# A change to a kernel

A Trainium2 kernel in Tile for eight cores. Each change is traced through the code before it is run; then its result is given, and at the end why.

## The inputs

From the reference program:

~~~python
D_MODEL = 1024
BATCH = 1
SEQ = 1024
DEPTH = 1
CHUNK = 64
Q_BLOCK = 128
A_HEADS = 8
A_HEAD_DIM = 64
A_WIDTH = A_HEADS * A_HEAD_DIM
IDX_HEADS = 8
IDX_DIM = 64
TOPK_MAX = 256
REL_BUCKETS = 32
REL_MAX_DIST = 128
B_WIDTH = 512
CONV_K = 31
PLE_DIM = 256
EPS = 1e-6
IN_SIZES = (A_WIDTH, A_WIDTH, A_WIDTH, A_WIDTH,
            IDX_HEADS * IDX_DIM, IDX_DIM, IDX_HEADS,
            2 * B_WIDTH, B_WIDTH,
            D_MODEL, D_MODEL)
IN_WIDTH = 4 * A_WIDTH + IDX_HEADS * IDX_DIM + IDX_DIM + IDX_HEADS + 3 * B_WIDTH + 2 * D_MODEL
kernel_name = "hybrid_dsa_conformer_gated_block"
_first_inputs = setup_float32
_narrow_inputs = setup_float32
~~~

The reference program's inputs, by name, type and shape, before any split over the cores:

~~~text
x: bfloat16 [1, 1024, 1024]
p: bfloat16 [1, 1, 1024, 256]
norm_in_g: bfloat16 [1, 1024]
w_in: bfloat16 [1, 1024, 6216]
conv_w: bfloat16 [1, 31, 1, 512]
conv_b: bfloat16 [1, 512]
conv_ln_g: bfloat16 [1, 512]
conv_ln_b: bfloat16 [1, 512]
w_branch_a: bfloat16 [1, 512, 1024]
w_branch_b: bfloat16 [1, 512, 1024]
w_out: bfloat16 [1, 1024, 1024]
ple_norm_g: bfloat16 [1, 1024]
w_ple_gate: bfloat16 [1, 1024, 1024]
w_ple_proj: bfloat16 [1, 256, 1024]
rel_bias: bfloat16 [32, 8]
final_norm_g: bfloat16 [1024]
~~~

## The kernel

This version passes the check below.

~~~python
import numpy as np
import ml_dtypes
import concourse.bass as bass
from concourse import mybir
ALL = ("core_a", "core_b", "hbm")
BF = mybir.dt.bfloat16
FH = mybir.dt.float16
F32 = mybir.dt.float32
ACTF = mybir.ActivationFunctionType
ALU = mybir.AluOpType
AX = mybir.AxisListType
GROUPS = [list(range(8))]
BIG = 1.0e30
NT = 16
TOPK = 256.0
def input_shard_spec():
    return {"x": (None, ALL, None), "p": (None, None, ALL, None)}
def _bucket_onehot():
    import math
    rel = np.arange(384) - 255
    half, max_exact = 16, 8
    base = np.where(rel > 0, half, 0)
    n = np.abs(rel)
    nf = np.maximum(n, 1).astype(np.float32)
    large = max_exact + (
        np.log(nf / np.float32(max_exact)).astype(np.float32)
        / np.float32(math.log(128 / max_exact))
        * np.float32(half - max_exact)
    ).astype(np.int32)
    large = np.minimum(large, half - 1)
    b = base + np.where(n < max_exact, n, large)
    oh = np.zeros((32, 384), np.float32)
    oh[b, np.arange(384)] = 1.0
    oh[15] -= 1.0
    return oh.astype(ml_dtypes.bfloat16)
def kernel(tc, ins, outs):
    nc = tc.nc
    x, p, w_in = ins["x"], ins["p"], ins["w_in"]
    out = outs[0]
    V, S, G, T, Q = nc.vector, nc.scalar, nc.gpsimd, nc.tensor, nc.sync
    bf = lambda a: np.ascontiguousarray(a.astype(ml_dtypes.bfloat16))
    c_onehot = nc.inline_tensor(_bucket_onehot(), name="c_onehot")
    c_mask = nc.inline_tensor(
        bf(np.where(np.arange(1792) < 896, -BIG, 0.0)[None, :]), name="c_mask")
    pw2 = (1.0 + 2.0**-12) * (2.0 ** -np.arange(1, NT + 2))
    c_pow2 = nc.inline_tensor(np.tile(pw2.astype(np.float32), (128, 1)), name="c_pow2")
    koh = np.zeros((4, 8, 1024), np.float16)
    for h in range(8):
        koh[h % 4, h, :] = 1.0
    c_koh = nc.inline_tensor(koh, name="c_koh")
    with (
        tc.sbuf_pool(name="c", bufs=1) as C,
        tc.psum_pool(name="ps", bufs=4) as PS,
        tc.psum_pool(name="pb", bufs=2) as PB,
        tc.psum_pool(name="pa", bufs=1) as PA,
        tc.tile_pool(name="dr", bufs=1, space=bass.MemoryType.DRAM) as DR,
    ):
        def ps(shape, dt=F32):
            return PS.tile(shape, dt, name="psf", tag="psf")
        def pb_(shape, dt=F32):
            return PB.tile(shape, dt, name="psb", tag="psb")
        xo = C.tile([128, 1024], BF, name="xo")
        Q.dma_start(out=xo[:], in_=x[0, :, :])
        pid = nc.sync.partition_id()
        pidv = nc.vector.partition_id()
        pida = nc.scalar.partition_id()
        g8 = C.tile([8, 128], BF, name="g8")
        Q.dma_start(out=g8[:], in_=ins["norm_in_g"][0, :].rearrange("(k p) -> k p", p=128))
        w_kw = C.tile([128, 8, 72], BF, name="w_kw")
        kp = lambda ap: ap.rearrange("(k p) c -> p k c", p=128)
        Q.dma_start(out=w_kw[:], in_=kp(w_in[0, :, 2560:2632]))
        kT = C.tile([68, 8, 1024], FH, name="kT")
        onehot = C.tile([32, 384], BF, name="onehot")
        Q.dma_start(out=onehot[:], in_=c_onehot[:, :])
        rb = C.tile([32, 8], BF, name="rb")
        Q.dma_start(out=rb[:], in_=ins["rel_bias"][:, :])
        Q.dma_start(out=kT[64:68, :, :], in_=c_koh[:, :, :])
        cw = C.tile([33, 128], BF, name="cw")
        G.memset(cw[:], 0.0)
        for b in range(2):
            Q.dma_start(out=cw[1 - b : 32 - b, b * 64 : b * 64 + 64], in_=ins["conv_w"][0, :, 0, bass.ds(pid * 64, 64)])
            Q.dma_start(out=cw[32:33, b * 64 : b * 64 + 64], in_=ins["conv_b"][0:1, bass.ds(pid * 64, 64)])
        w_qi = C.tile([128, 8, 512], BF, name="w_qi", tag="w_qi")
        Q.dma_start(out=w_qi[:], in_=kp(w_in[0, :, 2048:2560]))
        def shard(dst, c0, n):
            Q.dma_start(out=dst, in_=kp(w_in[0, :, bass.ds(pid * n + c0, n)]))
        w_kv = C.tile([128, 8, 128], BF, name="w_kv")
        shard(w_kv[:, :, 0:64], 512, 64)
        shard(w_kv[:, :, 64:128], 1024, 64)
        maskb = C.tile([128, 1024], BF, name="maskb")
        Q.dma_start(out=maskb[:, 0:896], in_=c_mask[0:1, bass.ds(pid * 128, 896)].to_broadcast([128, 896]))
        pow2 = C.tile([128, NT + 1], F32, name="pow2")
        Q.dma_start(out=pow2[:], in_=c_pow2[:, :])
        dum = C.tile([128, 512], FH, name="dum")
        G.memset(dum[:], 0.0)
        mhalf = C.tile([128, 1], F32, name="mhalf")
        V.memset(mhalf[:], -0.5)
        ones = C.tile([128, 128], BF, name="ones")
        V.memset(ones[:], 1.0)
        ident = C.tile([128, 128], BF, name="ident")
        G.affine_select(ident[:], ones[:], pattern=[[-1, 128]], compare_op=ALU.is_equal, fill=0.0,
                        base=0, channel_multiplier=1)
        identh = C.tile([128, 128], FH, name="identh")
        V.tensor_copy(identh[:], ident[:])
        flip = C.tile([128, 128], BF, name="flip")
        G.affine_select(flip[:], ones[:], pattern=[[1, 128]], compare_op=ALU.is_equal, fill=0.0,
                        base=-127, channel_multiplier=1)
        ident4 = C.tile([128, 4, 128], BF, name="ident4")
        V.tensor_copy(ident4[:], ident[:].unsqueeze(1).to_broadcast([128, 4, 128]))
        V.memset(maskb[:, 896:1024], 0.0)
        V.memset(maskb[0:64, 960:1024], -BIG)
        acc = PA.tile([128, 1024], F32, name="acc", tag="acc")
        for _ in range(8):
            T.matmul(acc[:, 0:512], dum[:, 0:128], dum[:], start=True, stop=True)
        kix2 = C.tile([64, 16, 128], FH, name="kix2")
        hTall = C.tile([128, 8, 8, 128], FH, name="hTall")
        vv = C.tile([128, 8, 8, 66], FH, name="vv")
        crecv = C.tile([128, 8, 64], FH, name="crecv")
        grecv = C.tile([128, 8, 384], FH, name="grecv")
        cc_cm = tc.collective(
            replica_groups=GROUPS,
            shared_outs=[kix2[:], hTall[:], kT[0:64], vv[:], crecv[:], grecv[:]], sems=6)
        cc = cc_cm.__enter__()
        junk = C.tile([128, 1024], BF, name="junk")
        junka = C.tile([128, 1024], BF, name="junka")
        ss2 = C.tile([128, 2], F32, name="ss2")
        S.activation(junka[:, 0:512], xo[:, 0:512], ACTF.Square, accum_out=ss2[:, 0:1])
        V.tensor_tensor_reduce(junk[:, 512:1024], xo[:, 512:1024], xo[:, 512:1024], 1.0, 0.0,
                               ALU.mult, ALU.add, ss2[:, 1:2])
        ms = C.tile([128, 1], F32, name="ms")
        V.tensor_tensor(ms[:], ss2[:, 0:1], ss2[:, 1:2], ALU.add)
        V.tensor_scalar(ms[:], ms[:], 1.0 / 1024, 1e-6, ALU.mult, ALU.add)
        r_o = C.tile([128, 1], F32, name="r_o")
        G.tensor_tensor(r_o[:], ms[:], mhalf[:], ALU.pow)
        gT = C.tile([128, 8], F32, name="gT")
        pg = ps([128, 8], BF)
        T.transpose(pg[:], g8[:], ident[0:8, 0:8])
        S.copy(gT[:], pg[:])
        hn = C.tile([128, 1024], FH, name="hn")
        hT = C.tile([128, 8, 128], FH, name="hT")
        for half in range(2):
            sl = slice(half * 512, half * 512 + 512)
            V.tensor_scalar(hn[:, sl], xo[:, sl], r_o[:], None, ALU.mult)
            pt = ps([128, 4, 128], FH)
            for k in range(4):
                kk = half * 4 + k
                T.transpose(pt[:, k, :], hn[:, kk * 128 : kk * 128 + 128], identh[:])
            if half == 0:
                V.tensor_tensor(hT[:, 0:4, :], pt[:], gT[:, 0:4].unsqueeze(2).to_broadcast([128, 4, 128]), ALU.mult)
            else:
                for k in range(4):
                    S.mul(hT[:, 4 + k, :], pt[:, k, :], gT[:, 4 + k : 5 + k])
        for _ in range(2):
            T.matmul(acc[:, 0:512], hT[:, 0, :], dum[:], start=True, stop=True)
        pk = ps([64, 128])
        for k in range(8):
            T.matmul(pk[:], w_kw[:, k, 0:64], hT[:, k, :], start=(k == 0), stop=(k == 7))
        kix_my = C.tile([64, 128], FH, name="kix_my")
        V.tensor_copy(kix_my[:], pk[:])
        for d in range(2):
            with tc.high_priority():
                cc.remote_dma_broadcast_einops(kix2[:, d * 8 : d * 8 + 8, :], kix_my[:], remote_sem=cc.sems[0],
                                               repeat="R p f -> S p R f")
        cc.wait_inc(cc.sems[0], 32, acquire=[kix2[:]])
        with tc.high_priority():
            cc.remote_dma_broadcast_einops(hTall[:], hT[:], remote_sem=cc.sems[1], repeat="R p k f -> S p R k f")
        cc.wait_inc(cc.sems[1], 16, acquire=[hTall[:]])
        pw = ps([128, 8])
        for k in range(8):
            T.matmul(pw[:], hT[:, k, :], w_kw[:, k, 64:72], start=(k == 0), stop=(k == 7))
        wabs = C.tile([128, 8], F32, name="wabs")
        S.activation(wabs[:], pw[:], ACTF.Abs)
        wsg = C.tile([128, 8], F32, name="wsg")
        V.tensor_scalar(wsg[:], pw[:], 0.0, 2.0, ALU.is_ge, ALU.mult)
        V.tensor_scalar(wsg[:], wsg[:], -1.0, None, ALU.add)
        wmx = C.tile([128, 1], F32, name="wmx")
        V.tensor_reduce(wmx[:], wabs[:], AX.X, ALU.max)
        V.tensor_scalar(wmx[:], wmx[:], 1e-30, 64.0, ALU.max, ALU.mult)
        V.reciprocal(wmx[:], wmx[:])
        V.tensor_scalar(wabs[:], wabs[:], wmx[:], None, ALU.mult)
        dsg = C.tile([128, 8, 128], FH, name="dsg")
        for h in range(8):
            V.tensor_scalar(dsg[:, h, :], identh[:], wsg[:, h : h + 1], None, ALU.mult)
        qix = C.tile([128, 4, 128], FH, name="qix")
        for _ in range(2):
            T.matmul(acc[:, 0:512], hT[:, 7, :], dum[:], start=True, stop=True)
        pq = ps([128, 4, 128])
        for m in range(4):
            for k in range(8):
                T.matmul(pq[:, m, :], w_qi[:, k, m * 128 : m * 128 + 128], hT[:, k, :],
                         start=(k == 0), stop=(k == 7))
        S.copy(qix[:, 0:2], pq[:, 0:2])
        V.tensor_copy(qix[:, 2:4], pq[:, 2:4])
        for _ in range(6):
            T.matmul(acc[:, 0:512], qix[:, 0, :], dum[:], start=True, stop=True)
        kixr = C.tile([128, 8, 128], FH, name="kixr")
        for n in range(2):
            V.tensor_copy(kixr[0:64, n * 4 : n * 4 + 4], kix2[:, bass.ds(pidv + 1 + 4 * n, 4), :])
            S.copy(kixr[64:128, n * 4 : n * 4 + 4], kix2[:, bass.ds(pida + 1 + 4 * n, 4), :])
        def gate(dst, after):
            G.tensor_copy(dst, after)
        def wload(src, kt, c0, n, name, after, tag=None):
            t = C.tile([128, kt, n], BF, name=name, tag=tag or name)
            if after is not None:
                gate(t[0:1, 0, 0:1], after)
            Q.dma_start(out=t[:], in_=kp(src[0, :, c0 : c0 + n]))
            return t
        g1 = kix2[0:1, 15, 0:1]
        w_gl = C.tile([128, 8, 128], BF, name="w_gl")
        gate(w_gl[0:1, 0, 0:1], g1)
        shard(w_gl[:, :, 0:64], 2632, 64)
        shard(w_gl[:, :, 64:128], 2632 + 512, 64)
        w_q = wload(w_in, 8, 0, 512, "w_q", g1)
        w_gz = C.tile([128, 8, 384], BF, name="w_gz")
        gate(w_gz[0:1, 0, 0:1], g1)
        shard(w_gz[:, :, 0:128], 4168, 128)
        shard(w_gz[:, :, 128:256], 5192, 128)
        shard(w_gz[:, :, 256:320], 1536, 64)
        shard(w_gz[:, :, 320:384], 3656, 64)
        cwT = C.tile([128, 34], F32, name="cwT")
        pcw = ps([128, 34], BF)
        T.transpose(pcw[:, 0:33], cw[:], ident[0:33, 0:33])
        S.copy(cwT[:, 0:33], pcw[:, 0:33])
        cwh = C.tile([128, 32], BF, name="cwh")
        gate(cwh[0:1, 0:1], g1)
        G.tensor_scalar(cwh[:], cwT[:, 0:32], 0.5, None, ALU.mult)
        dg = C.tile([128, 32, 64], BF, name="dg")
        for b in range(2):
            G.affine_select(dg[b * 64 : b * 64 + 64], cwh[b * 64 : b * 64 + 64].unsqueeze(2).to_broadcast([64, 32, 64]),
                            pattern=[[0, 32], [-1, 64]], compare_op=ALU.is_equal, fill=0.0, base=0,
                            channel_multiplier=1)
        rl = C.tile([128, 8, 1024], FH, name="rl", tag="big16")
        s = C.tile([128, 1024], F32, name="s")
        hi = C.tile([128, 2], F32, name="hi")
        nlo = C.tile([128, 2], F32, name="nlo")
        pend = []
        def score_sum(n, h):
            sl = slice(n * 512, n * 512 + 512)
            T.matmul(acc[:, sl], dsg[:, h, :], rl[:, h, sl], start=(h == 0), stop=(h == 7))
        for n in range(2):
            sl = slice(n * 512, n * 512 + 512)
            for hp in range(4):
                pds = [(pb_ if (n * 4 + hp) % 3 == 2 else ps)([128, 512]) for _ in range(2)]
                for b in range(2):
                    T.matmul(pds[b][:], qix[b * 64 : b * 64 + 64, hp, :], kixr[b * 64 : b * 64 + 64, n * 4 : n * 4 + 4, :],
                             start=True, stop=True)
                S.activation(rl[:, 2 * hp, sl], pds[0][:], ACTF.Relu, scale=wabs[:, 2 * hp : 2 * hp + 1])
                V.tensor_scalar(rl[:, 2 * hp + 1, sl], pds[1][:], 0.0, wabs[:, 2 * hp + 1 : 2 * hp + 2], ALU.max, ALU.mult)
                pend.append((n, 2 * hp))
                pend.append((n, 2 * hp + 1))
                while len(pend) > 4:
                    score_sum(*pend.pop(0))
            if n == 0:
                continue
            while pend:
                score_sum(*pend.pop(0))
        for n in range(2):
            sl = slice(n * 512, n * 512 + 512)
            V.tensor_tensor_reduce(s[:, sl], acc[:, sl], maskb[:, sl], 1.0, -3e38, ALU.add, ALU.max, hi[:, n : n + 1])
            V.tensor_tensor_reduce(junk[:, sl], maskb[:, sl], acc[:, sl], 1.0, -3e38, ALU.subtract, ALU.max,
                                   nlo[:, n : n + 1])
        with tc.high_priority():
            hi1 = C.tile([128, 1], F32, name="hi1")
            nlo1 = C.tile([128, 1], F32, name="nlo1")
            V.tensor_tensor(hi1[:], hi[:, 0:1], hi[:, 1:2], ALU.max)
            V.tensor_tensor(nlo1[:], nlo[:, 0:1], nlo[:, 1:2], ALU.max)
            rng = C.tile([128, 1], F32, name="rng")
            V.tensor_tensor(rng[:], hi1[:], nlo1[:], ALU.add)
            wid = C.tile([128, NT + 1], F32, name="wid")
            V.tensor_scalar(wid[:], pow2[:], rng[:], None, ALU.mult)
            slk = C.tile([128, 1], F32, name="slk")
            V.scalar_tensor_tensor(slk[:], rng[:], 2.0**-13, nlo1[:], ALU.mult, ALU.add)
            nslk = C.tile([128, 1], F32, name="nslk")
            V.tensor_scalar(nslk[:], slk[:], -1.0, None, ALU.mult)
            one = lambda name: C.tile([128, 1], F32, name=name, bufs=3)
            e = wid[:, 0:1]
            ub = nslk
            for i in range(NT):
                last = i == NT - 1
                c1, e2, ub2 = one("c1"), one("e"), one("ub")
                V.scalar_tensor_tensor(junk[:], s[:], e, ub[:].to_broadcast([128, 1024]), ALU.subtract, ALU.is_ge,
                                       accum_out=c1[:])
                V.scalar_tensor_tensor(ub2[:], e, ub[:], wid[:, i : i + 1] if last else wid[:, i + 1 : i + 2],
                                       ALU.add, ALU.subtract)
                V.tensor_scalar(e2[:], c1[:], TOPK - 0.5, wid[:, i : i + 1], ALU.is_ge, ALU.mult)
                e, ub = e2[:], ub2
            t1 = one("t1")
            V.tensor_tensor(t1[:], e, ub[:], ALU.add)
            M = C.tile([128, 1024], BF, name="M")
            V.tensor_scalar(M[:], s[:], t1[:], -BIG, ALU.is_lt, ALU.mult)
        kmy = C.tile([64, 16, 128], FH, name="kmy")
        vT = C.tile([64, 8, 128], FH, name="vT")
        vmy = C.tile([128, 16, 66], FH, name="vmy")
        G.memset(vmy[:, :, 64:66], 2.0)
        for n in range(2):
            pp = ps([128, 4, 128])
            for k in range(8):
                T.matmul(pp[:], w_kv[:, k, :], hTall[:, n * 4 : n * 4 + 4, k, :], start=(k == 0), stop=(k == 7))
            S.copy(kmy[:, n * 4 : n * 4 + 4, :], pp[0:64])
            G.tensor_copy(kmy[:, 8 + n * 4 : 12 + n * 4, :], kmy[:, n * 4 : n * 4 + 4, :])
            S.copy(vT[:, n * 4 : n * 4 + 4, :], pp[64:128])
        pv = ps([128, 8, 64], FH)
        for r in range(8):
            T.transpose(pv[:, r, :], vT[:, r, :], identh[0:64, 0:64])
        S.copy(vmy[:, 0:8, 0:64], pv[:])
        G.tensor_copy(vmy[:, 8:16, 0:64], vmy[:, 0:8, 0:64])
        def windows(t, n, step):
            ap = t[:, 1:9, 0:step]
            return bass.AP(ap.tensor, ap.offset, [list(ap.ap[0]), [step, 8], [1, n]])
        with tc.high_priority():
            cc.remote_dma_broadcast_einops(kT[0:64], windows(kmy, 1024, 128), remote_sem=cc.sems[2],
                                           rearrange="R p S f -> S p R f")
        cc.wait_inc(cc.sems[2], 16, acquire=[kT[0:64]])
        with tc.high_priority():
            cc.remote_dma_broadcast_einops(vv[:].rearrange("p h a f -> p h (a f)"), windows(vmy, 528, 66),
                                           remote_sem=cc.sems[3], rearrange="R p S f -> S p R f")
        cc.wait_inc(cc.sems[3], 16, acquire=[vv[:]])
        tab = C.tile([8, 384], BF, name="tab")
        pbt = ps([8, 384])
        T.matmul(pbt[:], rb[:], onehot[:], start=True, stop=True)
        S.copy(tab[:], pbt[:])
        tabd = DR.tile([8, 384], BF, name="tabd")
        Q.dma_start(out=tabd[:], in_=tab[:])
        Hk = C.tile([128, 8, 256], BF, name="Hk")
        win = tabd[:, 0:256]
        Q.dma_start(out=Hk[:], in_=bass.AP(win.tensor, win.offset, [[1, 128], [384, 8], [1, 256]]))
        qT = [C.tile([68, 4, 128], BF, name=f"qT{g}") for g in range(2)]
        pq2 = ps([128, 4, 128])
        for m in range(4):
            for k in range(8):
                T.matmul(pq2[:, m, :], w_q[:, k, m * 128 : m * 128 + 128], hT[:, k, :],
                         start=(k == 0), stop=(k == 7))
        for g in range(2):
            for b in range(2):
                S.mul(qT[g][0:64, b:4:2, :], pq2[b * 64 : b * 64 + 64, 2 * g : 2 * g + 2, :], 0.125)
        u2 = C.tile([128, 528], BF, name="u2")
        G.memset(u2[:, 0:15], 0.0)
        for n in range(2):
            pu = pb_([128, 512])
            for k in range(8):
                T.matmul(pu[:], w_gl[:, k, :], hTall[:, n * 4 : n * 4 + 4, k, :], start=(k == 0), stop=(k == 7))
            th = C.tile([64, 256, 2], FH, name="th", bufs=2)
            S.activation(th[:], pu[64:128].rearrange("p (a b) -> p a b", b=2), ACTF.Tanh, scale=0.5)
            lin = C.tile([64, 256, 2], FH, name="lin", bufs=2)
            S.copy(lin[:], pu[0:64].rearrange("p (a b) -> p a b", b=2))
            G.tensor_tensor(th[:], th[:], lin[:], ALU.mult)
            for b in range(2):
                G.tensor_tensor(u2[b * 64 : b * 64 + 64, 15 + n * 256 : 271 + n * 256], th[:, :, b], lin[:, :, b], ALU.add)
        kblk = lambda rows, h, jj: kT[0:rows, h, jj * 128 : jj * 128 + 128]
        Lb = C.tile([128, 8, 1024], BF, name="Lb", tag="big16")
        def logits(h):
            for n in range(2):
                pl = ps([128, 512])
                T.matmul(pl[:], qT[h // 4][0:64, h % 4, :], kT[0:64, h, n * 512 : n * 512 + 512],
                         start=True, stop=(n == 0))
                if n == 1:
                    T.matmul(pl[:, 256:512], flip[:], Hk[:, h, :], start=False, stop=True)
                S.copy(Lb[:, h, n * 512 : n * 512 + 512], pl[:])
        for h in range(4):
            logits(h)
        g2 = vmy[0:1, 15, 0:1]
        w_bb = wload(ins["w_branch_b"], 4, 0, 1024, "w_bb", g2)
        po = C.tile([128, 256], BF, name="po")
        Q.dma_start(out=po[:], in_=p[0, 0, :, :])
        w_pp = wload(ins["w_ple_proj"], 2, 0, 1024, "w_pp", g2)
        def bload(name, n, after, tag=None):
            t = C.tile([128, n], BF, name="b_" + name, tag=tag or "b_" + name)
            if after is not None:
                gate(t[0:1, 0:1], after)
            src = ins[name]
            src = src[0:1, :] if len(src.shape) == 2 else src[None, :]
            Q.dma_start(out=t[:], in_=src.to_broadcast([128, n]))
            return t
        ln_g = bload("conv_ln_g", 512, g2)
        ln_b = bload("conv_ln_b", 512, g2)
        w_ba = wload(ins["w_branch_a"], 4, 0, 1024, "w_ba", g2, "w_qi")
        w_o = wload(ins["w_out"], 8, 0, 1024, "w_o", g2)
        g_ple = bload("ple_norm_g", 1024, g2, "w_kv")
        def transpose_to(src, n, name, alloc):
            d = C.tile([128, n, 128], FH, name=name, tag={"mT": "hT", "h2T": "kixr"}.get(name, name))
            for a in range(0, n, 4):
                pt = alloc([128, 4, 128], FH)
                for k in range(4):
                    T.transpose(pt[:, k, :], src[:, (a + k) * 128 : (a + k) * 128 + 128], identh[:])
                (S.copy if a == 0 else V.tensor_copy)(d[:, a : a + 4, :], pt[:])
            return d
        def rowmm(lT, nk, w, n, alloc):
            pm = alloc([128, 512])
            for k in range(nk):
                T.matmul(pm[:], lT(k), w[:, k, n * 512 : n * 512 + 512], start=(k == 0), stop=(k == nk - 1))
            return pm
        pc = pb_([128, 512])
        for d in range(16):
            T.matmul(pc[:], dg[:, 2 * d : 2 * d + 2, :].rearrange("p a c -> p (a c)"), u2[:, d : d + 512],
                     start=(d == 0), stop=(d == 15))
        cT = C.tile([128, 512, 2], FH, name="cT")
        G.memset(cT[:], 0.0)
        for b in range(2):
            S.activation(cT[b * 64 : b * 64 + 64, :, 1 - b], pc[b * 64 : b * 64 + 64], ACTF.Identity,
                         bias=cwT[b * 64 : b * 64 + 64, 32:33])
        fold = C.tile([128, 64], FH, name="fold")
        for b in range(2):
            G.tensor_copy(fold[b * 64 : b * 64 + 64], identh[b * 64 : b * 64 + 64, b * 64 : b * 64 + 64])
        pct = pb_([128, 8, 64])
        for r in range(8):
            T.matmul(pct[:, r, :], cT[:, r * 64 : r * 64 + 64, :].rearrange("p m a -> p (m a)"), fold[:], start=True, stop=True)
        csend = C.tile([128, 8, 64], FH, name="csend")
        S.copy(csend[:], pct[:])
        with tc.high_priority():
            cc.remote_dma_broadcast_einops(crecv[:], csend[:], remote_sem=cc.sems[4],
                                           rearrange="R p S f -> S p R f")
        cc.wait_inc(cc.sems[4], 16, acquire=[crecv[:]])
        for h in range(4, 8):
            logits(h)
        gsend = C.tile([128, 8, 384], FH, name="gsend")
        for rp in range(4):
            pgt = pb_([128, 2, 256])
            for r in range(2):
                for k in range(8):
                    T.matmul(pgt[:, r, :], hTall[:, 2 * rp + r, k, :], w_gz[:, k, 0:256], start=(k == 0), stop=(k == 7))
            S.activation(gsend[:, 2 * rp : 2 * rp + 2, 0:256], pgt[:], ACTF.Tanh, scale=0.5)
        for rp in range(2):
            pgt = pb_([128, 4, 128])
            for r in range(4):
                for k in range(8):
                    T.matmul(pgt[:, r, :], hTall[:, 4 * rp + r, k, :], w_gz[:, k, 256:384], start=(k == 0), stop=(k == 7))
            S.copy(gsend[:, 4 * rp : 4 * rp + 4, 256:384], pgt[:])
        with tc.high_priority():
            cc.remote_dma_broadcast_einops(grecv[:], gsend[:], remote_sem=cc.sems[5], rearrange="R p S f -> S p R f")
        cc.wait_inc(cc.sems[5], 16, acquire=[grecv[:]])
        cc_cm.__exit__(None, None, None)
        w_pg = wload(ins["w_ple_gate"], 8, 0, 1024, "w_pg", None, "hTall")
        g_fin = bload("final_norm_g", 1024, None, "w_gl")
        with tc.high_priority():
            mx = C.tile([128, 8], F32, name="mx")
            PT = [C.tile([128, 8, 4, 128], FH, name=f"PT{g}", tag=("w_q", "PT1")[g]) for g in range(2)]
            am = C.tile([128, 512], FH, name="am")
            nmx = C.tile([128, 8], BF, name="nmx")
            pos = []
            for g in range(2):
                for hh_ in range(4):
                    h = g * 4 + hh_
                    V.tensor_tensor_reduce(junk[:], Lb[:, h, :], M[:], 1.0, -3e38, ALU.add, ALU.max, mx[:, h : h + 1])
                V.tensor_scalar(nmx[:, g * 4 : g * 4 + 4], mx[:, g * 4 : g * 4 + 4], -1.0, None, ALU.mult)
                pm = ps([4, 128], BF)
                T.transpose(pm[:], nmx[:, g * 4 : g * 4 + 4], ident[:])
                V.tensor_copy(qT[g][64:68, :, :], pm[:].unsqueeze(1).to_broadcast([4, 4, 128]))
                for jj in range(8):
                    pS = ps([128, 4, 128])
                    T.matmul(pS[:], M[:, jj * 128 : jj * 128 + 128], ident4[:], start=True, stop=False)
                    for hh_ in range(4):
                        h = g * 4 + hh_
                        if jj >= 6:
                            T.matmul(pS[:, hh_, :], Hk[:, h, jj * 128 - 768 : jj * 128 - 640], flip[:], start=False, stop=False)
                        T.matmul(pS[:, hh_, :], kblk(68, h, jj), qT[g][0:68, hh_, :], start=False, stop=(hh_ == 3))
                    S.activation(PT[g][:, jj], pS[:], ACTF.Exp)
                po_ = PA.tile([128, 4, 66], F32, name=f"po{g}", tag="acc")
                for hh_ in range(4):
                    h = g * 4 + hh_
                    for jj in range(8):
                        T.matmul(po_[:, hh_, :], PT[g][:, jj, hh_, :],
                                 vv[:, h, jj, :],
                                 start=(jj == 0), stop=(jj == 7))
                pos.append(po_)
                if g == 0:
                    om = C.tile([128, 4, 66], F32, name="om")
                    V.tensor_copy(om[:], po_[:])
                    pos[0] = om
        pTt = C.tile([128, 2, 128], BF, name="pTt")
        ptt = pb_([128, 2, 128], BF)
        for k in range(2):
            T.transpose(ptt[:, k, :], po[:, k * 128 : k * 128 + 128], ident[:])
        S.copy(pTt[:], ptt[:])
        e = C.tile([128, 1024], FH, name="e", tag="maskb")
        for n in range(2):
            S.mul(e[:, n * 512 : n * 512 + 512], rowmm(lambda k: pTt[:, k, :], 2, w_pp, n, pb_)[:], 0.5)
        cs = C.tile([128, 512], F32, name="cs", tag="hn")
        crf = crecv[:].rearrange("p a b -> p (a b)")
        st = C.tile([128, 6], F32, name="st")
        V.bn_stats(st[:], crf)
        mv = C.tile([128, 2], F32, name="mv")
        V.bn_aggr(mv[:], st[:])
        lv = C.tile([128, 1], F32, name="lv")
        V.tensor_scalar(lv[:], mv[:, 1:2], 1e-6, None, ALU.add)
        lr = C.tile([128, 1], F32, name="lr")
        G.tensor_tensor(lr[:], lv[:], mhalf[:], ALU.pow)
        V.scalar_tensor_tensor(cs[:], crf, mv[:, 0:1], ln_g[:], ALU.subtract, ALU.mult)
        V.scalar_tensor_tensor(cs[:], cs[:], lr[:], ln_b[:], ALU.mult, ALU.add)
        tcs = C.tile([128, 512], FH, name="tcs")
        S.activation(tcs[:], cs[:], ACTF.Tanh, scale=0.5)
        V.scalar_tensor_tensor(cs[:], tcs[:], 1.0, cs[:], ALU.add, ALU.mult)
        def silu2(c0, name):
            z = C.tile([128, 8, 64], FH, name=name)
            src = grecv[:, :, c0 : c0 + 64]
            S.activation(z[:], src, ACTF.Tanh, scale=0.5)
            V.scalar_tensor_tensor(z[:], z[:], 1.0, src, ALU.add, ALU.mult)
            return z[:].rearrange("p a b -> p (a b)")
        zb = silu2(320, "zb")
        za = silu2(256, "za")
        cz = C.tile([128, 512], FH, name="cz", tag="csend")
        V.scalar_tensor_tensor(cz[:], cs[:], 0.25, zb, ALU.mult, ALU.mult)
        tga = grecv[:, :, 0:128]
        tgb = grecv[:, :, 128:256]
        czT = transpose_to(cz, 4, "czT", pb_)
        yb = C.tile([128, 8, 128], FH, name="yb")
        for n in range(2):
            sl = slice(n * 4, n * 4 + 4)
            pyb = rowmm(lambda k: czT[:, k, :], 4, w_bb, n, pb_)
            V.scalar_tensor_tensor(yb[:, sl, :], tgb[:, sl, :], 1.0, pyb[:].rearrange("p (a b) -> p a b", b=128),
                                   ALU.add, ALU.mult)
        for g in range(2):
            pog = pos[g]
            rc = C.tile([128, 4], F32, name=f"rc{g}")
            V.reciprocal(rc[:], pog[:, :, 64])
            zz = C.tile([128, 4, 64], F32, name="zz", bufs=2)
            V.tensor_tensor(zz[:], za[:, g * 256 : g * 256 + 256].rearrange("p (h d) -> p h d", d=64),
                            rc[:].unsqueeze(2).to_broadcast([128, 4, 64]), ALU.mult)
            V.tensor_tensor(am[:, g * 256 : g * 256 + 256].rearrange("p (h d) -> p h d", d=64),
                            zz[:], pog[:, :, 0:64], ALU.mult)
        flat = lambda ap: ap.rearrange("p a b -> p (a b)")
        def tr_half(src, d, n):
            pt = ps([128, 4, 128], FH)
            for k in range(4):
                T.transpose(pt[:, k, :], src[:, (n * 4 + k) * 128 : (n * 4 + k) * 128 + 128], identh[:])
            S.copy(d[:, n * 4 : n * 4 + 2, :], pt[:, 0:2])
            V.tensor_copy(d[:, n * 4 + 2 : n * 4 + 4, :], pt[:, 2:4])
        def square_mm(lT, w):
            pm = [ps([128, 512]) for n in range(2)]
            for kh in range(2):
                for n in range(2):
                    for k in range(kh * 4, kh * 4 + 4):
                        T.matmul(pm[n][:], lT[:, k, :], w[:, k, n * 512 : n * 512 + 512], start=(k == 0), stop=(k == 7))
            return pm
        def rstd2(ss, name):
            m_ = C.tile([128, 1], F32, name=name + "m")
            V.tensor_tensor(m_[:], ss[:, 0:1], ss[:, 1:2], ALU.add)
            V.tensor_scalar(m_[:], m_[:], 1.0 / 1024, 1e-6, ALU.mult, ALU.add)
            r = C.tile([128, 1], F32, name=name)
            G.tensor_tensor(r[:], m_[:], mhalf[:], ALU.pow)
            return r
        rs = C.tile([128, 1], F32, name="rs")
        V.tensor_scalar(rs[:], r_o[:], 1.0, None, ALU.min)
        rsi = C.tile([128, 1], F32, name="rsi")
        V.reciprocal(rsi[:], rs[:])
        G.tensor_scalar(rsi[:], rsi[:], 0.5, None, ALU.mult)
        aT = C.tile([128, 4, 128], FH, name="aT")
        tr_half(am, aT, 0)
        mg = C.tile([128, 1024], FH, name="mg", tag="hn")
        yg = C.tile([128, 8, 128], FH, name="yg", tag="dg")
        mT = C.tile([128, 8, 128], FH, name="mT", tag="hT")
        for n in range(2):
            sl = slice(n * 4, n * 4 + 4)
            pya = rowmm(lambda k: aT[:, k, :], 4, w_ba, n, ps)
            V.scalar_tensor_tensor(yg[:, sl, :], tga[:, sl, :], 1.0, pya[:].rearrange("p (a b) -> p a b", b=128), ALU.add, ALU.mult)
            V.tensor_tensor(mg[:, n * 512 : n * 512 + 512], flat(yg[:, sl, :]), flat(yb[:, sl, :]), ALU.add)
            tr_half(mg, mT, n)
        x2 = C.tile([128, 1024], F32, name="x2", tag="s")
        x2e = C.tile([128, 1024], F32, name="x2e", tag="kmy")
        h2 = C.tile([128, 1024], FH, name="h2", tag="dsg")
        h2T = C.tile([128, 8, 128], FH, name="h2T", tag="kixr")
        ssx = C.tile([128, 2], F32, name="ssx")
        pm = square_mm(mT, w_o)
        for n in range(2):
            sl = slice(n * 512, n * 512 + 512)
            V.scalar_tensor_tensor(x2[:, sl], pm[n][:], 0.5, xo[:, sl], ALU.mult, ALU.add)
            V.scalar_tensor_tensor(h2[:, sl], x2[:, sl], rs[:], g_ple[:, sl], ALU.mult, ALU.mult)
            S.activation(junka[:, sl], x2[:, sl], ACTF.Square, accum_out=ssx[:, n : n + 1])
            tr_half(h2, h2T, n)
            G.tensor_tensor(x2e[:, sl], x2[:, sl], e[:, sl], ALU.add)
        r2 = rstd2(ssx, "r2")
        rt = C.tile([128, 1], F32, name="rt")
        G.tensor_tensor(rt[:], r2[:], rsi[:], ALU.mult)
        tg = C.tile([128, 1024], FH, name="tg", tag="vT")
        x3 = C.tile([128, 1024], F32, name="x3", tag="kix2")
        ssy = C.tile([128, 2], F32, name="ssy")
        pm = square_mm(h2T, w_pg)
        x3g = C.tile([128, 1024], F32, name="x3g", tag="s")
        for n in range(2):
            sl = slice(n * 512, n * 512 + 512)
            S.activation(tg[:, sl], pm[n][:], ACTF.Tanh, scale=rt[:])
            V.tensor_tensor(tg[:, sl], tg[:, sl], e[:, sl], ALU.mult)
            V.tensor_tensor(x3[:, sl], x2e[:, sl], tg[:, sl], ALU.add)
            S.activation(junka[:, sl], x3[:, sl], ACTF.Square, accum_out=ssy[:, n : n + 1])
            V.tensor_tensor(x3g[:, sl], x3[:, sl], g_fin[:, sl], ALU.mult)
        r3 = rstd2(ssy, "r3")
        yo = C.tile([128, 1024], BF, name="yo", tag="M")
        S.mul(yo[:, 0:384], x3g[:, 0:384], r3[:])
        V.tensor_scalar(yo[:, 384:1024], x3g[:, 384:1024], r3[:], None, ALU.mult)
        ya = C.tile([128, 8, 1024], BF, name="ya", tag="big16")
        with tc.collective(replica_groups=GROUPS, shared_outs=[ya[:]], sems=1) as cc2:
            cc2.remote_dma_broadcast_einops(ya[:], yo[:], remote_sem=cc2.sems[0], repeat="R p f -> S p R f")
            cc2.wait_inc(cc2.sems[0], 16, acquire=[ya[:]])
        Q.dma_start(out=out[0].rearrange("(r p) f -> p r f", p=128), in_=ya[:])
~~~

## The check

Each version is built for the chip and then run in the instruction-level simulator with its race detector on. The run must end, and the outputs must be finite and agree with the reference within bounds. A version can fail by a data race, a semaphore race, a deadlock, NaN or inf, wrong values, a read of memory that it has not written, or a refusal by the build. The simulator fills memory that was never written with NaN and refuses most reads of bytes that still belong to an earlier tile. Tile gives a tile its slot at its first write; tiles of one tag take their slots in the order in which the code first writes them, while other ready work may be reordered; a deadlock over slots is found when the kernel is built.

## Change 1, to the kernel above

~~~diff
--- before.py
+++ after.py
@@ -2,6 +2,7 @@
 import ml_dtypes
 import concourse.bass as bass
 from concourse import mybir
+from concourse.replica_groups import get_cc_xor_peer_info
 ALL = ("core_a", "core_b", "hbm")
 BF = mybir.dt.bfloat16
 FH = mybir.dt.float16
@@ -70,16 +71,6 @@
         kp = lambda ap: ap.rearrange("(k p) c -> p k c", p=128)
         Q.dma_start(out=w_kw[:], in_=kp(w_in[0, :, 2560:2632]))
         kT = C.tile([68, 8, 1024], FH, name="kT")
-        onehot = C.tile([32, 384], BF, name="onehot")
-        Q.dma_start(out=onehot[:], in_=c_onehot[:, :])
-        rb = C.tile([32, 8], BF, name="rb")
-        Q.dma_start(out=rb[:], in_=ins["rel_bias"][:, :])
-        Q.dma_start(out=kT[64:68, :, :], in_=c_koh[:, :, :])
-        cw = C.tile([33, 128], BF, name="cw")
-        G.memset(cw[:], 0.0)
-        for b in range(2):
-            Q.dma_start(out=cw[1 - b : 32 - b, b * 64 : b * 64 + 64], in_=ins["conv_w"][0, :, 0, bass.ds(pid * 64, 64)])
-            Q.dma_start(out=cw[32:33, b * 64 : b * 64 + 64], in_=ins["conv_b"][0:1, bass.ds(pid * 64, 64)])
         w_qi = C.tile([128, 8, 512], BF, name="w_qi", tag="w_qi")
         Q.dma_start(out=w_qi[:], in_=kp(w_in[0, :, 2048:2560]))
         def shard(dst, c0, n):
@@ -91,6 +82,11 @@
         Q.dma_start(out=maskb[:, 0:896], in_=c_mask[0:1, bass.ds(pid * 128, 896)].to_broadcast([128, 896]))
         pow2 = C.tile([128, NT + 1], F32, name="pow2")
         Q.dma_start(out=pow2[:], in_=c_pow2[:, :])
+        onehot = C.tile([32, 384], BF, name="onehot")
+        Q.dma_start(out=onehot[:], in_=c_onehot[:, :])
+        rb = C.tile([32, 8], BF, name="rb")
+        Q.dma_start(out=rb[:], in_=ins["rel_bias"][:, :])
+        Q.dma_start(out=kT[64:68, :, :], in_=c_koh[:, :, :])
         dum = C.tile([128, 512], FH, name="dum")
         G.memset(dum[:], 0.0)
         mhalf = C.tile([128, 1], F32, name="mhalf")
@@ -217,18 +213,12 @@
         shard(w_gz[:, :, 128:256], 5192, 128)
         shard(w_gz[:, :, 256:320], 1536, 64)
         shard(w_gz[:, :, 320:384], 3656, 64)
-        cwT = C.tile([128, 34], F32, name="cwT")
-        pcw = ps([128, 34], BF)
-        T.transpose(pcw[:, 0:33], cw[:], ident[0:33, 0:33])
-        S.copy(cwT[:, 0:33], pcw[:, 0:33])
-        cwh = C.tile([128, 32], BF, name="cwh")
-        gate(cwh[0:1, 0:1], g1)
-        G.tensor_scalar(cwh[:], cwT[:, 0:32], 0.5, None, ALU.mult)
-        dg = C.tile([128, 32, 64], BF, name="dg")
+        cw = C.tile([33, 128], BF, name="cw")
+        G.memset(cw[:], 0.0)
+        gate(cw[0:1, 64:65], g1)
         for b in range(2):
-            G.affine_select(dg[b * 64 : b * 64 + 64], cwh[b * 64 : b * 64 + 64].unsqueeze(2).to_broadcast([64, 32, 64]),
-                            pattern=[[0, 32], [-1, 64]], compare_op=ALU.is_equal, fill=0.0, base=0,
-                            channel_multiplier=1)
+            Q.dma_start(out=cw[1 - b : 32 - b, b * 64 : b * 64 + 64], in_=ins["conv_w"][0, :, 0, bass.ds(pid * 64, 64)])
+            Q.dma_start(out=cw[32:33, b * 64 : b * 64 + 64], in_=ins["conv_b"][0:1, bass.ds(pid * 64, 64)])
         rl = C.tile([128, 8, 1024], FH, name="rl", tag="big16")
         s = C.tile([128, 1024], F32, name="s")
         hi = C.tile([128, 2], F32, name="hi")
@@ -333,6 +323,17 @@
         for g in range(2):
             for b in range(2):
                 S.mul(qT[g][0:64, b:4:2, :], pq2[b * 64 : b * 64 + 64, 2 * g : 2 * g + 2, :], 0.125)
+        cwT = C.tile([128, 34], F32, name="cwT")
+        pcw = ps([128, 34], BF)
+        T.transpose(pcw[:, 0:33], cw[:], ident[0:33, 0:33])
+        S.copy(cwT[:, 0:33], pcw[:, 0:33])
+        cwh = C.tile([128, 32], BF, name="cwh")
+        G.tensor_scalar(cwh[:], cwT[:, 0:32], 0.5, None, ALU.mult)
+        dg = C.tile([128, 32, 64], BF, name="dg")
+        for b in range(2):
+            G.affine_select(dg[b * 64 : b * 64 + 64], cwh[b * 64 : b * 64 + 64].unsqueeze(2).to_broadcast([64, 32, 64]),
+                            pattern=[[0, 32], [-1, 64]], compare_op=ALU.is_equal, fill=0.0, base=0,
+                            channel_multiplier=1)
         u2 = C.tile([128, 528], BF, name="u2")
         G.memset(u2[:, 0:15], 0.0)
         for n in range(2):
@@ -584,10 +585,23 @@
             V.tensor_tensor(x3g[:, sl], x3[:, sl], g_fin[:, sl], ALU.mult)
         r3 = rstd2(ssy, "r3")
         yo = C.tile([128, 1024], BF, name="yo", tag="M")
-        S.mul(yo[:, 0:384], x3g[:, 0:384], r3[:])
-        V.tensor_scalar(yo[:, 384:1024], x3g[:, 384:1024], r3[:], None, ALU.mult)
         ya = C.tile([128, 8, 1024], BF, name="ya", tag="big16")
-        with tc.collective(replica_groups=GROUPS, shared_outs=[ya[:]], sems=1) as cc2:
-            cc2.remote_dma_broadcast_einops(ya[:], yo[:], remote_sem=cc2.sems[0], repeat="R p f -> S p R f")
-            cc2.wait_inc(cc2.sems[0], 16, acquire=[ya[:]])
-        Q.dma_start(out=out[0].rearrange("(r p) f -> p r f", p=128), in_=ya[:])
+        ones_in = lambda mask: bin(mask).count("1")
+        with tc.collective(replica_groups=GROUPS, shared_outs=[ya[:]], sems=2) as cc2:
+            S.mul(yo[:, 0:512], x3g[:, 0:512], r3[:])
+            V.tensor_scalar(yo[:, 512:1024], x3g[:, 512:1024], r3[:], None, ALU.mult)
+            for arm in tc.SwitchCoreId([mybir.EngineType.Pool], n=128):
+                r = arm.logical % 8
+                to = get_cc_xor_peer_info(arm.logical, r)
+                for n in range(2):
+                    sl = slice(n * 512, n * 512 + 512)
+                    cc2.remote_dma(ya[:, r, sl], yo[:, sl], remote_sem=cc2.sems[n], pid=to.peer_pid,
+                                   routing_id=to.peer_routing_id, dma_engine_mask=to.peer_dma_mask)
+                total = sum(ones_in(get_cc_xor_peer_info(arm.logical + q, q).peer_dma_mask) for q in range(8)) if r == 0 else 0
+                for n in range(2):
+                    if total:
+                        cc2.wait_inc(cc2.sems[n], total, acquire=[ya[:, :, n * 512 : n * 512 + 512]])
+        with tc.If(pid == 0):
+            for n in range(2):
+                sl = slice(n * 512, n * 512 + 512)
+                Q.dma_start(out=out[0, :, sl].rearrange("(r p) f -> p r f", p=128), in_=ya[:, :, sl])
~~~

### Trace

1. Inventory.
- Import of `get_cc_xor_peer_info`.
- Loads of `onehot`, `rb` and `kT[64:68]` move below `pow2`; the `cw` load leaves the preamble.
- `cw` memset, a new gate and its DMAs now stand after the `w_gz` shards.
- `cwT`, `pcw` (tag psf), `cwh` and `dg` move after the `qT` scaling; the `cwh` gate is gone.
- The tail: `yo` (tag M) is split 512/512 inside the collective. `ya` (tag big16) is filled by `remote_dma` from `SwitchCoreId` arms, with two semaphores and a popcount wait. The store to `out` sits under `tc.If(pid == 0)`, in two halves.

2. Do the moved loads still precede their readers? `onehot` and `rb` are read by `T.matmul(pbt[:], rb[:], onehot[:], ...)`, far below. `kT[64:68]` is read by `kblk(68, h, jj)`. The collective lists only `kT[0:64]`, so its remote writes and this load touch disjoint partitions. All three loads are still written before `cc_cm.__enter__()`. This closes.

3. The `cw` bytes. `G.memset(cw[:], 0.0)` covers [33, 128]. The gate copies one fp16 element of `kix2[0:1, 15, 0:1]` into `cw[0, 64]`. Is that junk left behind? For b=0 the DMA writes rows 1..31, columns 0..63. For b=1 it writes `cw[0:31, 64:128]`, rows 0..30, which includes [0, 64]. The junk is replaced by conv_w tap 0, and the overlap orders that DMA after the gate. Row 0 columns 0..63 and row 31 columns 64..127 stay zero; row 32 takes the bias in both halves. The contents equal the old ones.

Are the gate operands legal? Both are SBUF, and the Trainium skill's GPSIMD page lists `tensor_copy` among that engine's operations while excluding only PSUM. `g1` is defined above it, and `kix2` has been acquired by `cc.wait_inc(cc.sems[0], 32, ...)`.

4. The moved transpose. `pcw` is [128, 34] bf16 and takes one of four psf slots. At the new place `pq2` precedes it and is read by the four `S.mul` into `qT`. `pcw` is read by `S.copy(cwT[:, 0:33], ...)` directly after it is filled. No held psf tile waits for `pcw`, so the ring moves: `pbt`, `pq2`, `pcw`, then `pl` in `logits`. The block feeds `dg`, read by the `pc` loop `dg[:, 2 * d : 2 * d + 2, :]`, which is still later. `cwT[:, 32:33]` feeds the Identity bias, later too. Column 33 of `cwT` is never written, and `cwT[:, 0:32]` plus column 32 are the only reads.

The dropped `cwh` gate only wrote an element which the `tensor_scalar` covers. `cwT` comes from ScalarE and `cw` from DMA, so the data order is still carried by dependencies. `yg` with tag dg is first written after `dg`, and its slot size is unchanged. On Pool the block stands between the earlier `kmy`/`vmy` copies and `u2`. Its ancestors (the transpose, the copy, the `cw` DMAs) do not need a later Pool instruction, so no cycle arises.

5. The `yo` split. `S.mul(yo[:, 0:512], ...)` and `V.tensor_scalar(yo[:, 512:1024], ...)` cover 1024 columns without overlap. Inputs `x3g` and `r3` are complete before them. `M`, the former owner of the slot, is last read by the mask matmuls in the jj loop, long before.

6. Addressing of the sends. For core 0, r=0 and the peer is 0 xor 0 = 0. For core 3, r=3 and the peer by xor is 0. For core 7, the peer is 0. A higher arm such as logical 13 has r=5 and peer 8. Each core thus sends `yo[:, sl]` to `ya[:, r, sl]` of core 0 of its group: 8 disjoint rows, two halves each, shape [128, 512] on both sides. Every byte of core 0's `ya` is written once. The meaning changes from all-gather to gather; cores 1..7 receive nothing.

7. The wait count. In the passing code a broadcast from eight cores satisfies `wait_inc(..., 16)`, two increments per sender at each receiver, and two broadcasts satisfy 32. Here `total` for arm 0 sums the mask popcounts over q=0..7 of `get_cc_xor_peer_info(0 + q, q)`, which are exactly the infos the senders q use with r=q. If an increment is one per engine used, as the Trainium skill's DMA page describes for completion (each participating engine posts +1), sum and increments agree whatever each mask is. The helper's body is not printed.

Could one half satisfy the other's wait? n=0 uses `sems[0]` and n=1 uses `sems[1]`, and each wait needs every sender's full count, so neither passes early. Seven of eight residues compute `total` 0 and skip the wait; their semaphores receive nothing, so nothing unordered remains there.

8. Can the Pool switch stall? Core 0 issues its two self-sends before its waits; the other arms only send. Sends depend on `yo` and on the receiver's `ya` being free. Its old owners `rl` and `Lb` are read before: `Lb` by the `tensor_tensor_reduce` calls and the `rl` sums earlier still. `shared_outs=[ya[:]]` keeps the collective's announcement for `ya`, and no core's send waits on another core's `cc2.wait_inc`.

9. The store. On core 0 the Sync DMA reads `ya[:, :, sl]`, acquired by the Pool waits, and the dependency is within a core. `out[0, :, sl].rearrange("(r p) f -> p r f", p=128)` gives [128, 8, 512], matching the source. `pid` is Sync's own value and the If body holds Sync DMAs only, so the condition's engine matches.

Do cores 1..7 need to write? If the check compared each core's copy of `out`, theirs would be unwritten and NaN. The passing code stored the full result from every core. The printed check says only that the outputs agree with the reference. This cannot be resolved from the code; it remains the open risk. Under the If, cores 1..7 never read their unfilled `ya`, so there is no read of unwritten bytes there.

10. Build legality. `remote_dma` takes SBUF source and destination, bf16 both sides, with no cast. `x3g` and `r3` are legal operands for ScalarE and VectorE. No tile grows and no new tag is added, so space is unchanged.

11. Weighing. The moved weight path closes by the b=1 DMA overwriting the gate and by the unchanged readers. The riskiest new access is the store of `ya` on core 0, closed by `cc2.wait_inc(cc2.sems[n], total, acquire=...)`, whose sum mirrors the senders' masks. What stays doubtful is whether cores other than 0 owe an output; met, it would show as NaN. No printed line shows a fault, so the forecast is a pass, with moderate confidence.

Verdict before the run: it passes the check (chance of passing: 64 in 100).

### Result

The version passed the check.

## Why change 1 passed

A near version read memory that it had not written, or went out of bounds:

~~~text
concourse.bass_interp.WorkerFailure: Worker process crashed during simulation: 2 (exit code 1), 3 (exit code 1), 5 (exit code 1), 8 (exit code 1)
Worker 2 raised RuntimeError: Attempt to read data for sbuf tensor ya_1314 (id: 181) accessed memory that's potentially conflicting with
- Lb_633 (line 351, id: 122)
(The other workers' errors are in this exception's `raised`, and on stderr.)
~~~

From that version to this one:

~~~diff
--- before.py
+++ after.py
@@ -602,5 +602,6 @@
                     if total:
                         cc2.wait_inc(cc2.sems[n], total, acquire=[ya[:, :, n * 512 : n * 512 + 512]])
-        for n in range(2):
-            sl = slice(n * 512, n * 512 + 512)
-            Q.dma_start(out=out[0, :, sl].rearrange("(r p) f -> p r f", p=128), in_=ya[:, :, sl])
+        with tc.If(pid == 0):
+            for n in range(2):
+                sl = slice(n * 512, n * 512 + 512)
+                Q.dma_start(out=out[0, :, sl].rearrange("(r p) f -> p r f", p=128), in_=ya[:, :, sl])
~~~

The riskiest point is the final store. Every send goes to the sender's number xor its own residue `r`, so only core 0 of the group receives rows of `ya`; on cores 1 to 7 nothing writes that tile. There `total` is 0, so their arms announce no count. A read of `ya` after the join waits for the largest total over the arms, but the join pads the other arms up to it. On those cores the wait therefore ends with no row landed, and the big16 slot still carries the bytes of its earlier owner `Lb`.

`with tc.If(pid == 0):` keeps those cores from reading `ya`. The near version lacked only that line, and its `Q.dma_start(... in_=ya[:, :, sl])` ran on every core. Its message names a read of `ya_1314` that conflicts with `Lb_633`, which is that slot's previous tile; the mapping of worker numbers to cores is not printed.

On core 0 the store is safe because it is the later read of an acquired buffer. The DMA waits for the count of its half, the sum of the eight senders' mask popcounts, on that half's own semaphore. The rule that refuses stale bytes comes from the check and the message.

The moved `cw` load holds because the b=1 DMA overwrites the gate element. A simulator pass settles nothing about the chip.

The trace in hindsight. Step 9 decided it: "Under the If, cores 1..7 never read their unfilled `ya`". Step 11 instead ranks the core 0 store as riskiest, though the near version's run shows the guard to be the line that matters.

Step 9 is false in "acquired by the Pool waits": `wait_inc` executes nothing by default, and the Sync DMA that reads `ya` waits for the count itself. Step 8's order of "self-sends before its waits" therefore does no work. Step 7 is false where the other seven residues "skip the wait; their semaphores receive nothing": no peer's increment reaches them, but a reader after the join waits there too for the largest total, and the join pads those arms up to it.

Step 7 rested on the helper's unprinted body, and step 8 on an assumed announcement through `shared_outs`. The pass settles step 9's doubt: the check accepts an output stored by core 0 alone. It also shows the announced totals agree with the increments in this run.

To carry over. When an all-gather becomes a gather to one core, check that every read of the gathered tile is confined to the core that receives it, since the others still hold the slot's earlier tile.
